# A change to a kernel

A Trainium2 kernel in raw Bass. Each change is traced through the code before it is run; then its result is given, and at the end why.

## The inputs

From the reference program:

~~~python
D_MODEL = 1024
BATCH = 1
SEQ = 512
DEPTH = 2
MEM_LEN = 256
N_EVEN = (DEPTH + 1) // 2
N_ODD = DEPTH // 2
MIX_WIDTH = D_MODEL
EPS = 1e-6
Q_BLOCK = 128
HGRN_DIM = 128
HGRN_WIDTH = MIX_WIDTH // 2
HGRN_HEADS = HGRN_WIDTH // HGRN_DIM
HGRN_CHUNK = 64
DIFF_WIDTH = MIX_WIDTH - HGRN_WIDTH
DIFF_HEADS = 4
DIFF_V_DIM = DIFF_WIDTH // DIFF_HEADS
DIFF_QK_DIM = DIFF_V_DIM // 2
FOX_WIDTH = MIX_WIDTH // 2
FOX_HEADS = 8
FOX_DIM = FOX_WIDTH // FOX_HEADS
CONV_CH = MIX_WIDTH - FOX_WIDTH
CONV_WIDTH = 31
XATTN_HEADS = 4
XATTN_DIM = D_MODEL // XATTN_HEADS
D_FF = 2816
EVEN_IN = 4 * HGRN_WIDTH + 3 * DIFF_WIDTH
EVEN_SPLITS = [HGRN_WIDTH, 2 * HGRN_WIDTH, 3 * HGRN_WIDTH, 4 * HGRN_WIDTH,
               4 * HGRN_WIDTH + DIFF_WIDTH, 4 * HGRN_WIDTH + 2 * DIFF_WIDTH]
ODD_IN = 3 * FOX_WIDTH + FOX_HEADS + 2 * CONV_CH
ODD_SPLITS = [FOX_WIDTH, 2 * FOX_WIDTH, 3 * FOX_WIDTH, 3 * FOX_WIDTH + FOX_HEADS,
              3 * FOX_WIDTH + FOX_HEADS + CONV_CH]
~~~

The reference program's inputs, by name, type and shape:

~~~text
x: float32 [1, 512, 1024]
mem: float32 [1, 256, 1024]
ffn_norm_pre: float32 [2, 2, 1024]
ffn_norm_post: float32 [2, 2, 1024]
ffn_w_gate: float32 [2, 2, 1024, 2816]
ffn_w_up: float32 [2, 2, 1024, 2816]
ffn_w_down: float32 [2, 2, 2816, 1024]
mix_norm_pre: float32 [2, 1024]
mix_norm_post: float32 [2, 1024]
even_w_in: float32 [1, 1024, 3584]
even_w_out: float32 [1, 1024, 1024]
hgrn_lb_logits: float32 [1, 512]
hgrn_norm_g: float32 [1, 512]
diff_lambda: float32 [1, 4, 64]
diff_norm_g: float32 [1, 512]
odd_w_in: float32 [1, 1024, 2568]
odd_w_out: float32 [1, 1024, 1024]
fox_f_bias: float32 [1, 8]
conv_w: float32 [1, 31, 512]
conv_b: float32 [1, 512]
conv_ln_g: float32 [1, 512]
conv_ln_b: float32 [1, 512]
xattn_norm_pre: float32 [2, 1024]
xattn_norm_post: float32 [2, 1024]
mem_norm_g: float32 [2, 1024]
xattn_w_q: float32 [2, 1024, 1024]
xattn_w_kv: float32 [2, 1024, 2048]
xattn_w_o: float32 [2, 1024, 1024]
~~~

## The kernel

This version passes the check below. Parts that the changes do not touch are left out, as marked.

~~~python
import math
from collections import Counter
import numpy as np
import concourse.bass as bass
from concourse import mybir
D = 1024
SEQ = 512
MEM = 256
FF = 2816
DEPTH = 2
assert (DEPTH + 1) // 2 == 1
P = 128
KT = D // P
# ... lines 14 to 19 stand in the diff
SPLIT_SLOTS = 4
LOOKAHEAD = 3
# ... lines 22 to 24 left out
CONV_T = 4
# ... lines 26 to 30 left out
def stages():
    out = []
    def ffn(l, j):
        for n, (g0, ng) in enumerate(FF_PASSES):
            out.append(("gate_up", l, (j, n), ng, KT // PK))
            out.append(("down", l, (j, n), 2, ng))
# ... lines 37 to 44 stand in the diff
    return out
EVEN_COLS = [("a_f", 512), ("a_q", 0), ("a_g", 1536), ("a_i", 1024), ("b_q", 2048), ("b_k", 2560), ("b_v", 3072)]
ODD_COLS = [("d_a", 1544), ("d_g", 2056), ("c_f", 1536), ("c_q", 0), ("c_k", 512), ("c_v", 1024)]
TOKEN_MAJOR = ("a_i", "b_v", "c_v")
# ... lines 49 to 53 left out
def build(nc, A, out):
    f32, f32r, bf16, i8 = mybir.dt.float32, mybir.dt.float32r, mybir.dt.bfloat16, mybir.dt.int8
    ALU, ACT, AX = mybir.AluOpType, mybir.ActivationFunctionType, mybir.AxisListType
    MUL, ADD, SUB = ALU.mult, ALU.add, ALU.subtract
    LAM_INIT = 0.8 - 0.6 * math.exp(-0.3 * 0)
    FLOAT = 4
    top = [(int(nc.sbuf_base) + 511) // 512 * 512]
    def place(name, shape, dt=f32, at=None, size=FLOAT):
        n = (int(np.prod(shape[1:])) * size + 31) // 32 * 32
        if at is None:
            at = top[0]
            top[0] += n
        assert at + n <= nc.sbuf_usable_end, (name, at + n - nc.sbuf_usable_end)
        return nc.alloc_sbuf_tensor_at(name, shape, dt, offset=at)
    NB = 4 * SEQ
# ... lines 69 to 71 left out
    x_at = top[0]
    xhi = place("xhi", [P, KT, SEQ], f32r)
    xlo = place("xlo", [P, KT, SEQ], f32r)
    raw = place("raw", [P, RAW_SLOTS, PK, GC])
    whi = place("whi", [P, SPLIT_SLOTS, PK, GC], f32r)
    wlo = place("wlo", [P, SPLIT_SLOTS, PK, GC], f32r)
    memT = place("memT", [P, KT, MEM])
    ring_at = top[0]
    ring = place("ring", [P, 4, SEQ])
    rsb = place("rsb", [P, SEQ])
# ... lines 82 to 100 left out
    at = lambda n: w_at + n * FLOAT
# ... lines 102 to 105 left out
    level_f = place("level_f", [P, P], f32, at(3712))
    head_sel_f = place("head_sel_f", [FOX_HEADS, FOX_HEADS, P], f32, at(3840))
# ... lines 108 to 114 stand in the diff
    up = place("up", [P, 2, SEQ], f32, at(13312))
    a_b = place("a_b", [P, 4, SEQ], f32, at(0))
    a_k = place("a_k", [P, 4, SEQ], f32, at(NB))
    a_q = place("a_q", [P, 4, SEQ], f32, at(2 * NB))
    a_g = place("a_g", [P, 4, SEQ], f32, at(3 * NB))
    a_v = place("a_v", [P, TT, SEQ], f32, at(4 * NB))
    b_q = place("b_q", [P, 4, SEQ], f32, at(5 * NB))
    b_k = place("b_k", [P, 4, SEQ], f32, at(6 * NB))
    b_v = place("b_v", [P, TT, SEQ], f32, at(7 * NB))
    alibi = place("alibi", [4, SEQ], f32r, at(8 * NB))
    soft = place("soft", [P, 4, SEQ], f32, y_at)
    logf = place("logf", [P, 4, SEQ], f32, y_at + NB * FLOAT)
# ... lines 127 to 134 stand in the diff
    UN = CONV_T * (U0 + SEQ)
    u = place("u", [P, CONV_T, U0 + SEQ], f32, at(0))
    sg = place("sg", [P, CONV_T, SEQ], f32, at(UN))
    conv = place("conv", [P, CONV_T, SEQ], f32, at(UN + NB))
    c_q = place("c_q", [P, 4, SEQ], f32, at(UN + 2 * NB))
    c_k = place("c_k", [P, 4, SEQ], f32, at(UN + 3 * NB))
    c_v = place("c_v", [P, TT, SEQ], f32, at(UN + 4 * NB))
# ... lines 142 to 152 stand in the diff
    def sem(name):
        return nc.alloc_semaphore(name)
    x_loaded, mem_loaded, rows_loaded, small_loaded, stored = map(sem, (
        "x_loaded", "mem_loaded", "rows_loaded", "small_loaded", "stored"))
    raw_full = [sem(f"raw_full{i}") for i in range(RAW_SLOTS)]
    hi_made, lo_made, pieces_used = map(sem, ("hi_made", "lo_made", "pieces_used"))
    bank_free = [sem("even_banks_free"), sem("odd_banks_free")]
    vector_step, scalar_step, pool_step = map(sem, ("vector_step", "scalar_step", "pool_step"))
    consts_ready, tables_ready, vec_ready, mem_squared, mem_scaled, memT_ready, lam_exp = map(sem, (
        "consts_ready", "tables_ready", "vec_ready", "mem_squared", "mem_scaled", "memT_ready", "lam_exp"))
    transposed = sem("transposed")
    h_ready, xhi_ready, xlo_ready, m_hi_ready, m_lo_ready = map(sem, (
        "h_ready", "xhi_ready", "xlo_ready", "m_hi_ready", "m_lo_ready"))
    h_squared, h_added, h_summed, ring_squared, ring_summed = map(sem, (
        "h_squared", "h_added", "h_summed", "ring_squared", "ring_summed"))
    var_ready, rstd_ready, diag_ready, spread_ready, spread_used = map(sem, (
        "var_ready", "rstd_ready", "diag_ready", "spread_ready", "spread_used"))
    gate_scaled, up_scaled, gate_silu, product_ready, mid_hi_ready, mid_lo_ready = map(sem, (
        "gate_scaled", "up_scaled", "gate_silu", "product_ready", "mid_hi_ready", "mid_lo_ready"))
    y_tile_done, y_ready, proj_ready, v_ready, y_mixed = map(sem, ("y_tile_done", "y_ready", "proj_ready", "v_ready", "y_mixed"))
    scores_ready, negmax_ready, exp_done, probs_ready = map(sem, (
# ... lines 174 to 180 stand in the diff
        "decay_ready", "cross_ready", "cross_scores", "cross_copied", "cum_ready", "cum_hi_ready", "cum_lo_ready"))
    sigmoid_ready, conv_ready, conv_summed, conv_centred, conv_scaled = map(sem, (
        "sigmoid_ready", "conv_ready", "conv_summed", "conv_centred", "conv_scaled"))
    y_silu = sem("y_silu")
# ... lines 185 to 191 stand in the diff
    def straight(kind, ng):
# ... lines 193 to 200 left out
        return kind in ("even_in", "odd_in", "xq") or (kind == "gate_up" and arg[1] == 0)
    def gain_of(kind, l, arg):
        return {"even_in": MIX_PRE, "odd_in": MIX_PRE, "xq": X_PRE}[kind] + l * KT if kind != "gate_up" else \
            FFN_PRE + (2 * l + arg[0]) * KT
    def ends_sublayer(kind, arg):
        return kind in ("mix_out", "xo") or (kind == "down" and arg[1] == 1)
# ... lines 207 to 211 left out
    class Engine:
# ... lines 213 to 216 left out
        def run(self, ins, s=None, n=1):
            s = self.chain if s is None else s
            self.made[s.name] += n
            ins.then_inc(s, n)
            self.last = (s, self.made[s.name])
        def own(self):
            self.eng.wait_ge(*self.last)
        def await_(self, s, n=1):
            self.seen[s.name] += n
            self.eng.wait_ge(s, self.seen[s.name])
        def release_banks(self):
            self.eng.wait_ge(*self.last).then_inc(bank_free[self.group % 2], 1)
        def group_done(self):
            self.eng.wait_ge(pieces_used, self.piece + SPLIT_SLOTS)
# ... lines 231 to 233 left out
    def _(sp):
        sp.dma_start(x_in[:], A["x"][0].rearrange("(t p) d -> p t d", p=P)).then_inc(x_loaded, 16)
        r = 0
        for name in ("ffn_norm_pre", "ffn_norm_post", "mix_norm_pre", "mix_norm_post",
                     "xattn_norm_pre", "xattn_norm_post"):
            src = A[name]
            src = src.rearrange("l j (k p) -> (l j k) p", p=P) if len(src.shape) == 3 else \
                src.rearrange("l (k p) -> (l k) p", p=P)
            sp.dma_start(rows[r:r + src.shape[0], 0, :], src).then_inc(rows_loaded, 16)
            r += src.shape[0]
        r = 0
        for name in ("mem_norm_g", "hgrn_norm_g", "diff_norm_g", "conv_b", "conv_ln_g", "conv_ln_b"):
            src = A[name].rearrange("l (k p) -> (l k) p", p=P)
            sp.dma_start(rows[r:r + src.shape[0], 1, :], src).then_inc(rows_loaded, 16)
            r += src.shape[0]
        sp.dma_start(rows[0:CONV_W * CONV_T, 2, :],
                     A["conv_w"][0].rearrange("w (c p) -> (w c) p", p=P)).then_inc(rows_loaded, 16)
        sp.dma_start(mem_in[:], A["mem"][0].rearrange("(t p) d -> p t d", p=P)).then_inc(mem_loaded, 16)
        sp.dma_start(lam_in[:], A["diff_lambda"].broadcast_to([P, 4, 64])).then_inc(small_loaded, 16)
        with nc.allow_non_contiguous_dma("eight biases, one to a partition"):
            sp.dma_start(fbias[:, 0:1], A["fox_f_bias"].rearrange("o h -> h o")).then_inc(small_loaded, 16)
        def load(base, g, halves):
            slot = base % RAW_SLOTS
            sp.wait_ge(lo_made, base + 1 + 4 * g)
            for dst, src in halves(slot):
                sp.dma_start(dst, src).then_inc(raw_full[slot], 16)
        def two_rows(w, k0, c0):
            def halves(slot):
                for i in range(2):
                    yield raw[:, slot, i, :], w[(k0 + i) * P:(k0 + i + 1) * P, c0:c0 + GC]
            return halves
        def gate_and_up(l, j, kp, c0):
            def halves(slot):
                for i, name in enumerate(("ffn_w_gate", "ffn_w_up")):
# ... lines 268 to 273 stand in the diff
                src = w.rearrange("(k p) n -> p k n", p=P)
                for i in range(2):
                    yield dst[:, 4 * i:4 * i + 4, :], src[:, 4 * i:4 * i + 4, c0:c0 + P]
            return halves
        piece = 0
        for kind, l, arg, ng, np_ in STAGES:
            if kind == "gate_up":
# ... lines 281 to 292 left out
                continue
            for g in range(ng):
                for kp in range(group_pieces(kind, g, np_)):
# ... lines 296 to 301 stand in the diff
                        name, c0 = ODD_COLS[g]
                        w = A["odd_w_in"][l // 2]
# ... lines 304 to 310 stand in the diff
        assert piece == total_pieces
# ... lines 312 to 316 left out
    def _(pool):
        E = Engine(pool, pool_step)
# ... lines 319 to 340 left out
        E.run(g.affine_select(out=causal_neg[:], in_=causal_neg[:], compare_op=ALU.is_ge, fill=NEG, base=0,
                              pattern=[[-1, P]], channel_multiplier=1))
# ... lines 343 to 380 left out
        for kind, l, arg, ng, np_ in STAGES:
# ... lines 382 to 411 left out
    def _(act):
        E = Engine(act, scalar_step)
        a = nc.scalar.activation
        def split(base, g=0):
            slot = base % RAW_SLOTS
            act.wait_ge(raw_full[slot], 32 * (base // RAW_SLOTS + 1) + 32 * g)
            act.wait_ge(pieces_used, base + 1 + 4 * g)
            a(flat(whi[:, slot]), flat(raw[:, slot]), ACT.Copy).then_inc(hi_made, 1)
# ... lines 420 to 423 left out
        def open_input(gain):
            for k in range(KT):
                E.await_(h_ready)
                E.run(a(xhi[:, k, :], h[:, k, :], ACT.Copy, scale=vec[:, gain + k:gain + k + 1]), xhi_ready)
                E.run(a(y[:, k, :], h[:, k, :], ACT.Square), h_squared)
            split(E.piece + LOOKAHEAD)
# ... lines 430 to 434 left out
        def input_hi(k, ready=None):
            if ready is not None:
                E.await_(ready)
            E.run(a(xhi[:, k, :], y[:, k, :], ACT.Copy), xhi_ready)
        def input_from_y():
            for k in range(KT):
# ... lines 441 to 451 stand in the diff
                    if i >= 2:
                        act.wait_ge(probsT_ready, t0 + i - 1)
                    nk = nk_of(i)
                    for m in range(2):
# ... lines 456 to 473 stand in the diff
                E.own()
# ... lines 475 to 478 left out
        for p in range(LOOKAHEAD):
            split(p)
        mids = 0
# ... lines 482 to 496 stand in the diff
                        if not (skip_split and kp == 0):
                            split(base + kp + LOOKAHEAD, g)
# ... lines 499 to 501 left out
                    a(mid_hi[:, tile, :], up[:], ACT.Copy).then_inc(mid_hi_ready, 1)
# ... lines 503 to 515 left out
            for g in range(straight(kind, ng)):
# ... lines 517 to 523 left out
                if kind in ("mix_out", "xo", "down"):
# ... lines 525 to 528 left out
                    else:
                        E.seen[y_ready.name] += 4
                elif name in TOKEN_MAJOR:
                    dst = {"a_i": a_v, "b_v": b_v, "c_v": c_v}[name]
# ... lines 533 to 542 stand in the diff
                    if name == "a_f":
                        E.run(a(a_k[:], a_b[:], ACT.Sigmoid, scale=-1.0))
                        E.run(a(soft[:], a_b[:], ACT.Abs))
# ... lines 546 to 562 left out
            if kind == "even_in":
                base, done = E.piece, LOOKAHEAD
# ... lines 565 to 578 left out
                E.await_(proj_ready, 2)
# ... lines 580 to 585 left out
                E.run(a(tile_decay[:], a_b[:].rearrange("p h (t j) -> p h t j", j=P)[:, :, :, P - 1], ACT.Exp),
                      decay_ready)
                E.await_(level_diff)
# ... lines 589 to 594 stand in the diff
                for k in range(4):
                    square_into_ring(y[:, k, :])
                def meanwhile(i):
                    if i >= TT + 1 and (i - TT - 1) % TT == 0:
                        E.own()
                        square_into_ring(y[:, 4 + (i - TT - 1) // TT, :])
# ... lines 601 to 613 stand in the diff
                for c in range(CONV_T):
                    E.await_(conv_scaled)
                    E.run(a(y[:, 4 + c, :], conv[:, c, :], ACT.Silu, scale=vec[:, LN_G + c:LN_G + c + 1],
# ... lines 617 to 626 left out
    def _(dve):
        E = Engine(dve, vector_step)
        v = nc.vector
        def split(base, g=0):
            slot = base % RAW_SLOTS
            dve.wait_ge(hi_made, base + 1 + 4 * g)
            v.tensor_tensor(flat(wlo[:, slot]), flat(raw[:, slot]), flat(whi[:, slot]).bitcast(f32),
                            SUB).then_inc(lo_made, 1)
# ... lines 635 to 653 left out
        def input_lo(k, gain=None):
# ... lines 655 to 657 left out
            else:
                E.run(v.scalar_tensor_tensor(out=xlo[:, k, :], in0=h[:, k, :], scalar=vec[:, gain + k:gain + k + 1],
                                             in1=xhi[:, k, :].bitcast(f32), op0=MUL, op1=SUB), xlo_ready)
        def memory_lo(l):
            for k in range(KT):
# ... lines 663 to 669 stand in the diff
            E.await_(rstd_ready)
# ... lines 671 to 673 left out
            for k in range(KT):
# ... lines 675 to 679 left out
                if k >= 1 and next_gain is not None:
# ... lines 681 to 688 stand in the diff
                    nk = nk_of(i)
                    E.run(v.tensor_reduce(out=negmax[:, i % 2, :], in_=PS[:, 2 * (i % 2):2 * (i % 2) + 2, 0:nk],
                                          axis=AX.X, op=ALU.max, negate=True))
                    E.own()
                    E.run(v.tensor_scalar(negmax[:, i % 2, :], negmax[:, i % 2, :], scale, None, MUL), negmax_ready)
                if meanwhile is not None:
                    meanwhile(i)
                if i >= 1:
                    j = (i - 1) % 2
                    nk = nk_of(i - 1)
                    E.await_(exp_done, 2)
                    E.run(v.reciprocal(recip[:, j, :], rowsum[:, j, :]))
                    E.own()
                    p0, p1 = probs[:, j, 0, 0:nk], probs[:, j, 1, 0:nk]
                    if differential:
                        E.run(v.tensor_scalar(p1, p1, recip[:, j, 1:2], lam[:, 6:7], MUL, MUL))
                        E.own()
                        E.run(v.scalar_tensor_tensor(out=p0, in0=p0, scalar=recip[:, j, 0:1], in1=p1,
                                                     op0=MUL, op1=ADD), probs_ready)
# ... lines 708 to 713 stand in the diff
        E.run(v.tensor_reduce(out=lam[:, 0:2], in_=lam_in[:, 0:4:2, :], axis=AX.X, op=ADD), lam_exp)
# ... lines 715 to 752 left out
        def convolve(n):
            for _ in range(n):
                next(conv_left, None)
# ... lines 756 to 760 left out
        for n_stage, (kind, l, arg, ng, np_) in enumerate(STAGES):
            base_piece = E.piece
            stats = from_h(kind, arg)
            other = 4 * ((E.group + 1) % 2)
            if kind == "gate_up":
                def body(base, g, n, tile, with_stats=False, bank=0):
# ... lines 767 to 772 left out
                    dve.wait_ge(pieces_used, base + 4 + SPLIT_SLOTS + 4 * g)
# ... lines 774 to 776 left out
                    v.tensor_tensor(gate[:], PS[:, bank:bank + 2, :],
                                    rsb[:].unsqueeze(1).broadcast_to([P, 2, SEQ]), MUL).then_inc(gate_scaled, 1)
                    if started:
                        dve.wait_ge(mid_lo_ready, n - 1)
                    v.tensor_tensor(up[:], PS[:, bank + 2:bank + 4, :],
                                    rsb[:].unsqueeze(1).broadcast_to([P, 2, SEQ]), MUL).then_inc(up_scaled, 1)
                    dve.wait_ge(up_scaled, n).then_inc(bank_free[bank // 4], 1)
                    dve.wait_ge(mid_hi_ready, n)
                    v.tensor_tensor(mid_lo[:, tile, :], up[:], mid_hi[:, tile, :].bitcast(f32),
                                    SUB).then_inc(mid_lo_ready, 1)
# ... lines 787 to 795 left out
                E.last = (mid_lo_ready, mids)
# ... lines 797 to 804 stand in the diff
            for g in range(straight(kind, ng)):
# ... lines 806 to 815 left out
                if kind in ("down", "mix_out", "xo"):
# ... lines 817 to 819 left out
                    for c in range(4):
# ... lines 821 to 823 left out
                        elif by_tile:
                            E.group_done()
                        if kind == "down" and arg[1] == 1:
                            E.run(v.tensor_tensor(y[:, k, :], PS[:, bank + c, :], y[:, k, :], ADD), y_ready)
# ... lines 828 to 834 stand in the diff
                    E.run(v.tensor_tensor(c_z[:, 0, :], PS[0:FOX_HEADS, bank, :], rsb[0:FOX_HEADS, :], MUL))
                    E.release_banks()
                    E.run(v.tensor_scalar(c_z[:, 0, :], c_z[:, 0, :], fbias[:, 0:1], None, ADD), proj_ready)
# ... lines 838 to 845 left out
                    E.await_(cum_hi_ready)
# ... lines 847 to 861 stand in the diff
                        E.run(v.scalar_tensor_tensor(out=logf[:], in0=a_b[:], scalar=0.0, in1=soft[:],
                                                     op0=ALU.min, op1=SUB))
# ... lines 864 to 873 left out
            if kind == "even_in":
                E.run(v.memset(scoresT[:], 0.0))
                base, done = E.piece, LOOKAHEAD
# ... lines 877 to 890 left out
                def halves(t, L):
                    t = t.rearrange("p (b r j) -> p b r j", r=2, j=L)
                    return t[:, :, 0, :], t[:, :, 1, :]
                def level_sub(n):
                    L = LEVELS[n]
# ... lines 896 to 903 left out
                def level_mul(n):
                    L = LEVELS[n]
# ... lines 906 to 963 left out
                def meanwhile(i):
# ... lines 965 to 972 left out
                    if i - 1 in SPREAD_AT:
# ... lines 974 to 976 left out
                        c = 4 * k if k < 4 else 0
# ... lines 978 to 985 stand in the diff
                variance(PS[:, other, 0:2 * TT], HEAD, 2 * TT)
# ... lines 987 to 989 left out
                    scale_head(6 + n, other + 1 + n)
# ... lines 991 to 997 stand in the diff
                E.own()
# ... lines 999 to 1011 left out
            if kind == "xq":
                attention(8, lambda i: MEM, 0.0625, False)
# ... lines 1014 to 1020 stand in the diff
                E.await_(transposed)
                E.run(v.tensor_copy(x_in[:, t, i * 512:(i + 1) * 512], PS[:, 2 * t + i, :]), y_mixed)
    @block.tensor
# ... lines 1024 to 1033 stand in the diff
                last = mm(PS[:, bank, t * P:(t + 1) * P], ones[:], diag[:, t, :], start=True, stop=True)
            E.run(last, spread_ready)
        def column_sums(bank, c0, tile, start, stop):
# ... lines 1037 to 1044 left out
        def wait_banks(group):
            if group >= 2:
                pe.wait_ge(bank_free[group % 2], group // 2)
# ... lines 1048 to 1054 stand in the diff
                if i >= 2:
                    pe.wait_ge(exp_done, e0 + 2 * (i - 1))
                E.run(qk(i), scores_ready)
            scores(0)
            scores(1)
            for i in range(n_steps):
                bl = blocks(i)
                E.await_(probs_ready, len({m for m, _ in bl}))
                if i >= 1:
                    pe.wait_ge(probsT_copied, c0 + i)
                for n, (m, kt) in enumerate(bl):
                    last = nc.tensor.transpose(blocks_of(4, 6)[:, n, :], probs[:, i % 2, m, kt * P:(kt + 1) * P],
                                               ident[:])
# ... lines 1068 to 1079 stand in the diff
            pe.wait_ge(exp_done, e0 + 2 * n_steps)
            pe.wait_ge(o_copied, o0 + n_steps)
        def weights(base, g=0):
            pe.wait_ge(lo_made, base + 1 + RAW_SLOTS + 4 * g)
        def feature_major(slot, kp, n_kp, bank, src_hi, src_lo, k_of, n=SEQ):
            for i in range(PK):
                k = k_of(kp, i)
                for c in range(4):
                    cols = slice(c * P, (c + 1) * P)
                    last = three(PS[:, bank + c, 0:n], whi[:, slot, i, cols], wlo[:, slot, i, cols],
                                 src_hi[:, k, :], src_lo[:, k, :], kp + i == 0, kp == n_kp - 1 and i == PK - 1)
            return last
        def last_piece(slot, kp, bank, src_hi, src_lo, k_of):
            for c in range(4):
                cols = slice(c * P, (c + 1) * P)
# ... lines 1095 to 1101 left out
        def token_major(slot, kp, n_kp, bank, src_hi, src_lo, tiles):
            for i in range(PK):
                k = 2 * kp + i
                for t in range(tiles):
                    toks = slice(t * P, (t + 1) * P)
                    last = three(PS[:, bank + t, :], src_hi[:, k, toks], src_lo[:, k, toks],
                                 whi[:, slot, i, :], wlo[:, slot, i, :], kp + i == 0,
                                 kp == n_kp - 1 and i == PK - 1)
            return last
# ... lines 1111 to 1131 left out
        E.await_(mem_scaled, MT)
# ... lines 1133 to 1137 left out
        pe.wait_ge(transposed, E.made[transposed.name]).then_inc(pieces_used, SPLIT_SLOTS)
        E.await_(memT_ready)
# ... lines 1140 to 1150 stand in the diff
                    for kp in range(4):
                        weights(base + kp, g)
# ... lines 1153 to 1155 left out
                        slot = (base + kp) % SPLIT_SLOTS
                        feature_major(slot, kp, 4, bank, xhi, xlo, lambda a_, b_: 2 * a_ + b_).then_inc(pieces_used, 1)
# ... lines 1158 to 1178 left out
            for g in range(straight(kind, ng)):
                wait_banks(E.group)
                if kind == "mix_out" and l % 2 == 0 and g == 1:
                    pe.wait_ge(head_scaled, KT)
# ... lines 1183 to 1186 left out
                for kp in range(n_kp):
                    weights(E.piece)
                    slot = E.piece % SPLIT_SLOTS
                    by_tile = ends_sublayer(kind, arg) and g == 1 and kp == n_kp - 1
                    if kind == "down":
# ... lines 1192 to 1201 stand in the diff
                            forget_gates(slot, bank) if name == "c_f" else \
                            token_major(slot, kp, 4, bank, xhi, xlo, TT) if name in TOKEN_MAJOR else \
                            feature_major(slot, kp, 4, bank, xhi, xlo, lambda a_, b_: 2 * a_ + b_)
                    last.then_inc(pieces_used, 1)
# ... lines 1206 to 1228 left out
            if kind == "even_in":
                base = E.piece
# ... lines 1231 to 1233 left out
                def b_piece(p):
# ... lines 1235 to 1238 left out
                    slot = (base + p) % SPLIT_SLOTS
                    last = token_major(slot, kp, 4, b_bank, xhi, xlo, TT) if g == 2 else \
                        feature_major(slot, kp, 4, b_bank, xhi, xlo, lambda a_, b_: 2 * a_ + b_)
                    last.then_inc(pieces_used, 1)
# ... lines 1243 to 1285 left out
                E.await_(o_copied)
                def qk(i):
                    hd, qb = i // TT, i % TT
# ... lines 1289 to 1296 left out
                def pv(i, o):
                    hd, qb = i // TT, i % TT
                    for kt in range(qb + 1):
                        last = mm(o[:, 0:P], b_v[:, kt, hd * P:(hd + 1) * P], even_probs[1][:, kt, :],
                                  start=kt == 0, stop=kt == qb)
                    return last
                def meanwhile(i):
# ... lines 1304 to 1306 left out
                    if i in (6, 10):
                        pe.wait_ge(head_scaled, 4 if i == 6 else 5)
                        square_sums(5, 0)
                    if i in SPREAD_AT:
                        k = SPREAD_AT.index(i)
# ... lines 1312 to 1318 stand in the diff
                E.await_(cum_lo_ready)
                def qk(i):
                    pair, qb = i // TT, i % TT
# ... lines 1322 to 1331 left out
                def pv(i, o):
                    pair, qb = i // TT, i % TT
                    for m in range(2):
                        c = (2 * pair + m) * 64
                        for kt in range(qb + 1):
# ... lines 1337 to 1343 stand in the diff
                E.run(last, conv_summed)
# ... lines 1345 to 1350 left out
            if kind == "xq":
                for q in range(2):
                    wait_banks(E.group + q)
                def qk(i):
                    pair, qb = i // TT, i % TT
# ... lines 1356 to 1362 stand in the diff
                    pair = i // TT
                    for m in range(2):
                        for half in range(2):
# ... lines 1366 to 1372 stand in the diff
        pe.wait_ge(h_ready, KT * (1 + 4 * DEPTH))
# ... lines 1374 to 1396 left out
~~~

## The check

Each version is built for the chip and then run in the instruction-level simulator with its race detector on. The run must end, and the outputs must be finite and agree with the reference within bounds. A version can fail by a data race, a semaphore race, a deadlock, NaN or inf, wrong values, a read of memory that it has not written, or a refusal by the build. The simulator fills memory that was never written with NaN and refuses most reads of bytes that still belong to an earlier tile.

## Change 1, to the kernel above

~~~diff
--- before.py
+++ after.py
@@ -14,6 +14,7 @@
 TT = SEQ // P
 MT = MEM // P
 EPS = 1e-6
+KV_GROUPS = 2 * D // 256
 GC = 512
 PK = 2
 RAW_SLOTS = 4
@@ -37,8 +38,8 @@
     for l in range(DEPTH):
         ffn(l, 0)
         out.append(("even_in", l, None, 7, 4) if l % 2 == 0 else ("odd_in", l, None, 6, 4))
+        out.append(("kv", l, None, KV_GROUPS, 2))
         out.append(("mix_out", l, None, 2, 4))
-        out.append(("kv", l, None, 4, 4))
         out.append(("xq", l, None, 2, 4))
         out.append(("xo", l, None, 2, 4))
         ffn(l, 1)
@@ -108,7 +109,7 @@
     position = place("position", [4, SEQ], f32, at(4864))
     slope = place("slope", [4, 8], f32, at(5376))
     x_in = place("x_in", [P, TT, D], f32, y_at)
-    square_sum = place("square_sum", [P, SEQ], f32, at(7 * NB + SEQ))
+    square_sum = place("square_sum", [P, SEQ], f32, at(11520))
     mid_hi = place("mid_hi", [P, 12, SEQ], f32r, at(0))
     mid_lo = place("mid_lo", [P, 12, SEQ], f32r, at(6144))
     gate = place("gate", [P, 2, SEQ], f32, at(12288))
@@ -127,8 +128,8 @@
     cross = place("cross", [P, 24, P], f32, y_at)
     lv = place("lv", [P, 2, 4 * SEQ], f32, y_at)
     scoresT = place("scoresT", [P, 16, P], f32, ring_at)
-    kd2 = place("kd2", [P, 4, 2, P], f32, x_at + 3 * NB * FLOAT)
-    kd3 = place("kd3", [P, 4, P], f32, x_at + (3 * NB + 1024) * FLOAT)
+    kd2 = place("kd2", [P, 4, 2, P], f32, x_at + 2 * NB * FLOAT)
+    kd3 = place("kd3", [P, 4, P], f32, x_at + (2 * NB + 1024) * FLOAT)
     even_probs = place("even_probs", [P, 2, 2, SEQ], f32, at(0)), place("even_probsT", [P, 2 * TT, P], f32, at(NB))
     x_probs = place("probs", [P, 2, 2, SEQ], f32, x_at), place("probsT", [P, 2 * TT, P], f32, x_at + NB * FLOAT)
     U0 = CONV_W - 1
@@ -142,11 +143,11 @@
     c_z = place("c_z", [FOX_HEADS, 3, SEQ], f32, at(UN + 5 * NB))
     cum_hi = place("cum_hi", [FOX_HEADS, SEQ], f32r, at(UN + 5 * NB + 1536))
     cum_lo = place("cum_lo", [FOX_HEADS, SEQ], f32r, at(UN + 5 * NB + 2048))
-    m_hi = place("m_hi", [P, KT, MEM], f32r, at(0))
-    m_lo = place("m_lo", [P, KT, MEM], f32r, at(NB))
-    x_k = place("x_k", [P, KT, MEM], f32, at(2 * NB))
-    x_v = place("x_v", [P, MT, D], f32, at(3 * NB))
-    x_q = place("x_q", [P, KT, SEQ], f32, at(4 * NB))
+    m_hi = [place(f"m_hi{n}", [P, KT, MEM], f32r, x_at + c * NB * FLOAT) for n, c in enumerate((1, 2))]
+    m_lo = place("m_lo", [P, KT, MEM], f32r, x_at + 3 * NB * FLOAT)
+    x_k = [place(f"x_k{n}", [P, KT, MEM], f32, at(c)) for n, c in enumerate((2 * NB, UN + 5 * NB + 2560))]
+    x_v = [place(f"x_v{n}", [P, MT, D], f32, at(c)) for n, c in enumerate((4 * NB, UN))]
+    x_q = [place(f"x_q{n}", [P, KT, SEQ], f32, at(c)) for n, c in enumerate((5 * NB, UN + NB))]
     PS = nc.alloc_psum_tensor("ps", [P, 8, 512], f32)
     flat = lambda t: t.rearrange("p a b -> p (a b)")
     blocks_of = lambda b0, b1: PS[:, b0:b1, :].rearrange("p a (b j) -> p (a b) j", j=P)
@@ -174,7 +175,7 @@
         "scores_ready", "negmax_ready", "exp_done", "probs_ready"))
     probsT_ready, probsT_copied, o_ready, o_copied = map(sem, (
         "probsT_ready", "probsT_copied", "o_ready", "o_copied"))
-    head_scaled = sem("head_scaled")
+    head_scaled, kv_copied = sem("head_scaled"), sem("kv_copied")
     softplus_ready, level_diff, level_exp, level_ready, level_scores, level_merged = map(sem, (
         "softplus_ready", "level_diff", "level_exp", "level_ready", "level_scores", "level_merged"))
     decay_ready, cross_ready, cross_scores, cross_copied, cum_ready, cum_hi_ready, cum_lo_ready = map(sem, (
@@ -185,7 +186,8 @@
     STAGES = stages()
     total_pieces = sum(ng * n for _, _, _, ng, n in STAGES) - 3 * (DEPTH // 2)
     SPREAD_AT = [2, 3, 4, 5, 8, 12]
-    HI_AT = [n + 4 for n in SPREAD_AT]
+    HI_AT = [n + 4 for n in SPREAD_AT[:4]]
+    KV_PIECES = 2 * KV_GROUPS
     A_GROUPS = 4
     def b_pieces(n):
         return min(2 + 3 * n // 2, 12)
@@ -268,6 +270,13 @@
                     w = A[name][l, j].rearrange("(k p) n -> p k n", p=P)
                     yield raw[:, slot, :, i * 256:(i + 1) * 256], w[:, 2 * kp:2 * kp + 2, bass.ds(c0, 256)]
             return halves
+        def four_rows(w, k0, c0):
+            def halves(slot):
+                dst = raw[:, slot].rearrange("p a (b n) -> p (a b) n", n=256)
+                src = w.rearrange("(k p) n -> p k n", p=P)
+                for i in range(0, 4, 2):
+                    yield dst[:, i:i + 2, :], src[:, k0 + i:k0 + i + 2, c0:c0 + 256]
+            return halves
         def forget_rows(w, c0):
             def halves(slot):
                 dst = raw[:, slot].rearrange("p a (b n) -> p (a b) n", n=P)
@@ -296,6 +305,8 @@
                     if kind == "down":
                         j, n = arg
                         src = two_rows(A["ffn_w_down"][l, j], 2 * FF_PASSES[n][0] + 2 * kp, g * GC)
+                    elif kind == "kv":
+                        src = four_rows(A["xattn_w_kv"][l], 4 * kp, g * 256)
                     elif kind == "even_in":
                         src = two_rows(A["even_w_in"][l // 2], 2 * kp, EVEN_COLS[g][1])
                     elif kind == "odd_in":
@@ -304,7 +315,7 @@
                         src = forget_rows(w, c0) if name == "c_f" else two_rows(w, 2 * kp, c0)
                     else:
                         w = {"mix_out": A["even_w_out" if l % 2 == 0 else "odd_w_out"][l // 2],
-                             "kv": A["xattn_w_kv"][l], "xq": A["xattn_w_q"][l], "xo": A["xattn_w_o"][l]}[kind]
+                             "xq": A["xattn_w_q"][l], "xo": A["xattn_w_o"][l]}[kind]
                         src = two_rows(w, 2 * kp, g * GC)
                     load(piece, 0, src)
                     piece += 1
@@ -441,11 +452,12 @@
                 input_hi(k)
         def memory_input(l):
             for k in range(KT):
-                E.run(a(m_hi[:, k, :], memT[:, k, :], ACT.Copy,
+                E.run(a(m_hi[l % 2][:, k, :], memT[:, k, :], ACT.Copy,
                         scale=vec[:, MEM_G + l * KT + k:MEM_G + l * KT + k + 1]), m_hi_ready)
-        def attention(n_steps, nk_of, scale, n_blocks, o_copy, buffers=x_probs, meanwhile=None):
+        def attention(n_steps, nk_of, scale, n_blocks, o_copy, buffers=x_probs, meanwhile=None, kv_layer=None):
             probs, probsT = buffers
             t0, o0 = E.seen[probsT_ready.name], E.seen[o_ready.name]
+            base = E.piece
             for i in range(n_steps + 2):
                 if i < n_steps:
                     E.await_(negmax_ready)
@@ -456,18 +468,29 @@
                         E.run(a(probs[:, i % 2, m, 0:nk], PS[:, 2 * (i % 2) + m, 0:nk], ACT.Exp,
                                 bias=negmax[:, i % 2, m:m + 1], scale=scale,
                                 accum_out=rowsum[:, i % 2, m:m + 1]), exp_done)
+                if kv_layer is not None and 1 <= i <= KV_PIECES:
+                    split(base + i + LOOKAHEAD - 1)
+                if i >= 2:
+                    E.await_(o_ready)
+                    dst, src = o_copy(i - 2)
+                    E.run(a(dst, src, ACT.Copy), o_copied)
                 if 1 <= i <= n_steps:
                     E.await_(probsT_ready)
                     if i >= 2:
                         act.wait_ge(o_ready, o0 + i - 1)
                     n = n_blocks(i - 1)
                     E.run(a(probsT[:, 0:n, :], blocks_of(4, 6)[:, 0:n, :], ACT.Copy), probsT_copied)
-                if i >= 2:
-                    E.await_(o_ready)
-                    dst, src = o_copy(i - 2)
-                    E.run(a(dst, src, ACT.Copy), o_copied)
+                if kv_layer is not None:
+                    if 2 <= i <= KV_PIECES and i % 2 == 0:
+                        g = i // 2 - 1
+                        act.wait_ge(pieces_used, base + i + SPLIT_SLOTS)
+                        k = x_k[kv_layer % 2][:, 2 * g:2 * g + 2, :] if g < 4 else \
+                            x_v[kv_layer % 2][:, :, (g - 4) * 256:(g - 3) * 256]
+                        E.run(a(k, PS[:, 7, :].rearrange("p (a n) -> p a n", n=256), ACT.Copy), kv_copied)
                 if meanwhile is not None:
                     meanwhile(i)
+            if kv_layer is not None:
+                E.piece += KV_PIECES
         act.wait_ge(mem_loaded, 16)
         for t in range(MT):
             if t:
@@ -482,15 +505,10 @@
         for kind, l, arg, ng, np_ in STAGES:
             base_piece = E.piece
             early = from_h(kind, arg)
-            if early and kind != "xq":
+            if kind == "kv":
+                continue
+            if early:
                 open_input(gain_of(kind, l, arg))
-            if kind == "mix_out":
-                memory_input(l)
-            if kind == "kv":
-                open_input(gain_of("xq", l, None))
-                early = True
-            if kind == "xq":
-                early = False
             if kind == "gate_up":
                 def body(base, g, n, tile, skip_split=False):
                     for kp in range(4):
@@ -533,10 +551,6 @@
                     E.group_done()
                     for t in range(TT):
                         E.run(a(dst[:, t, :], PS[:, bank + t, :], ACT.Copy, scale=rstd_in[:, t:t + 1]), v_ready)
-                    E.release_banks()
-                elif kind == "kv" and g >= 2:
-                    E.group_done()
-                    E.run(a(x_v[:, :, (g - 2) * GC:(g - 1) * GC], PS[:, bank:bank + MT, :], ACT.Copy), v_ready)
                     E.release_banks()
                 else:
                     E.await_(proj_ready)
@@ -589,6 +603,7 @@
                 E.run(a(lv[:, 1, :], lv[:, 1, :], ACT.Exp), decay_ready)
                 E.await_(cross_scores)
                 E.run(a(cross[:], blocks_of(0, 6), ACT.Copy), cross_copied)
+                memory_input(l)
                 E.await_(o_ready)
                 E.run(a(y[:, 0:4, :], PS[:, 0:4, :], ACT.Copy), o_copied)
                 E.own()
@@ -601,13 +616,17 @@
                     if i in HI_AT:
                         input_hi(HI_AT.index(i), y_mixed)
                 attention(16, lambda i: (i % TT + 1) * P, 0.125, lambda i: i % TT + 1,
-                          lambda i: (y[:, 4 + i // TT, i % TT * P:(i % TT + 1) * P], PS[:, 6 + i % 2, 0:P]),
-                          even_probs, meanwhile)
+                          lambda i: (y[:, 4 + i // TT, i % TT * P:(i % TT + 1) * P], PS[:, 6, 0:P]),
+                          even_probs, meanwhile, l)
+                E.group_done()
                 for k in range(len(HI_AT), KT):
                     input_hi(k, y_mixed)
             if kind == "odd_in":
+                E.group_done()
+                memory_input(l)
                 attention(16, lambda i: (i % TT + 1) * P, 0.125, lambda i: 2 * (i % TT + 1),
-                          lambda i: (y[:, i // TT, i % TT * P:(i % TT + 1) * P], PS[:, 6 + i % 2, 0:P]))
+                          lambda i: (y[:, i // TT, i % TT * P:(i % TT + 1) * P], PS[:, 6, 0:P]),
+                          kv_layer=l)
                 for c in range(CONV_T):
                     E.await_(conv_centred)
                     square_into_ring(conv[:, c, :])
@@ -663,7 +682,7 @@
                 E.await_(m_hi_ready)
                 c = MEM_G + l * KT + k
                 E.run(v.scalar_tensor_tensor(out=m_lo[:, k, :], in0=memT[:, k, :], scalar=vec[:, c:c + 1],
-                                             in1=m_hi[:, k, :].bitcast(f32), op0=MUL, op1=SUB), m_lo_ready)
+                                             in1=m_hi[l % 2][:, k, :].bitcast(f32), op0=MUL, op1=SUB), m_lo_ready)
         def close_sublayer(kind, l, arg, bank, next_gain):
             E.await_(ring_summed, 8)
             variance(PS[:, bank, 0:TT], D, TT)
@@ -681,8 +700,9 @@
                     input_lo(k - 1, next_gain)
             if next_gain is not None:
                 input_lo(KT - 1, next_gain)
-        def attention(n_steps, nk_of, scale, differential, buffers=x_probs, meanwhile=None):
+        def attention(n_steps, nk_of, scale, differential, buffers=x_probs, meanwhile=None, with_kv=False):
             probs, _ = buffers
+            base = E.piece
             for i in range(n_steps + 1):
                 if i < n_steps:
                     E.await_(scores_ready)
@@ -708,6 +728,10 @@
                     else:
                         E.run(v.tensor_scalar(p0, p0, recip[:, j, 0:1], None, MUL), probs_ready)
                         E.run(v.tensor_scalar(p1, p1, recip[:, j, 1:2], None, MUL), probs_ready)
+                if with_kv and i >= 1:
+                    split(base + i + LOOKAHEAD - 1)
+            if with_kv:
+                E.piece += KV_PIECES
         dve.wait_ge(small_loaded, 32)
         E.run(v.tensor_tensor(lam_in[:, 0:4:2, :], lam_in[:, 0:4:2, :], lam_in[:, 1:4:2, :], MUL))
         E.own()
@@ -797,8 +821,8 @@
                 E.piece += 4 * ng
                 E.group += ng
                 continue
-            if kind == "mix_out":
-                memory_lo(l)
+            if kind == "kv":
+                continue
             first_bank = 4 * (E.group % 2)
             if kind == "odd_in":
                 E.run(v.memset(u[:, :, 0:U0], 0.0))
@@ -828,7 +852,7 @@
                         else:
                             E.run(v.tensor_copy(y[:, k, :], PS[:, bank + c, :]), y_ready)
                     E.release_banks()
-                elif name in TOKEN_MAJOR or (kind == "kv" and g >= 2):
+                elif name in TOKEN_MAJOR:
                     pass
                 elif name == "c_f":
                     E.group_done()
@@ -847,15 +871,11 @@
                     E.run(v.tensor_tensor(cum_lo[:], c_z[:, 0, :], cum_hi[:].bitcast(f32), SUB), cum_lo_ready)
                 else:
                     E.group_done()
-                    if kind == "kv":
-                        E.run(v.tensor_copy(x_k[:, 4 * g:4 * g + 4, :], PS[:, bank:bank + 4, 0:MEM]), proj_ready)
-                    else:
-                        dst = {"a_f": a_b, "a_q": a_q, "a_g": a_g, "b_q": b_q, "b_k": b_k, "d_g": sg,
-                               "c_q": c_q, "c_k": c_k}.get(name)
-                        dst = dst[:] if dst is not None else u[:, :, U0:] if name == "d_a" else \
-                            x_q[:, 4 * g:4 * g + 4, :]
-                        E.run(v.tensor_tensor(dst, PS[:, bank:bank + 4, :],
-                                              rsb[:].unsqueeze(1).broadcast_to([P, 4, SEQ]), MUL), proj_ready)
+                    dst = {"a_f": a_b, "a_q": a_q, "a_g": a_g, "d_g": sg, "c_q": c_q, "c_k": c_k}.get(name)
+                    dst = dst[:] if dst is not None else u[:, :, U0:] if name == "d_a" else \
+                        x_q[l % 2][:, 4 * g:4 * g + 4, :]
+                    E.run(v.tensor_tensor(dst, PS[:, bank:bank + 4, :],
+                                          rsb[:].unsqueeze(1).broadcast_to([P, 4, SEQ]), MUL), proj_ready)
                     E.release_banks()
                     if name == "a_f":
                         E.await_(softplus_ready)
@@ -978,8 +998,10 @@
                         make_diag(rstd[:, c:c + 4])
                     if i - 2 in HI_AT:
                         input_lo(HI_AT.index(i - 2))
-                attention(16, lambda i: (i % TT + 1) * P, 0.125, True, even_probs, meanwhile)
-                for k in range(sum(n + 2 <= 16 for n in HI_AT), len(HI_AT)):
+                memory_lo(l)
+                attention(16, lambda i: (i % TT + 1) * P, 0.125, True, even_probs, meanwhile, True)
+                E.group_done()
+                for k in range(len(HI_AT), 6):
                     input_lo(k)
                 other = 4 * ((E.group + 1) % 2)
                 E.await_(ring_summed, 2)
@@ -991,7 +1013,9 @@
                 for n in range(2):
                     input_lo(6 + n)
             if kind == "odd_in":
-                attention(16, lambda i: (i % TT + 1) * P, 0.125, False, x_probs, lambda i: convolve(2))
+                E.group_done()
+                memory_lo(l)
+                attention(16, lambda i: (i % TT + 1) * P, 0.125, False, x_probs, lambda i: convolve(2), True)
                 convolve(CONV_T * CONV_W)
                 E.await_(conv_summed)
                 E.run(v.tensor_scalar(var[:, 0:TT], PS[:, 0, 0:TT], 1.0 / (CONV_T * P), None, MUL))
@@ -1014,7 +1038,7 @@
                 for k in range(KT):
                     input_lo(k)
             if ends_sublayer(kind, arg):
-                nxt = next(((k2, l2, a2) for k2, l2, a2, _, _ in STAGES[n_stage + 1:] if k2 != "kv"), None)
+                nxt = next(((k2, l2, a2) for k2, l2, a2, _, _ in STAGES[n_stage + 1:]), None)
                 close_sublayer(kind, l, arg, first_bank, gain_of(*nxt) if nxt else None)
         for t in range(TT):
             for i in range(2):
@@ -1024,10 +1048,32 @@
     def _(pe):
         E = Engine(pe, None)
         mm = nc.tensor.matmul
-        def three(out_ap, lh, ll, rh, rl, start, stop):
-            mm(out_ap, lh, rl, start=start, stop=False)
-            mm(out_ap, ll, rh, start=False, stop=False)
-            return mm(out_ap, lh, rh, start=False, stop=stop)
+        def three(out_ap, lh, ll, rh, rl, start, stop, skip_group_check=False):
+            mm(out_ap, lh, rl, start=start, stop=False, skip_group_check=skip_group_check)
+            mm(out_ap, ll, rh, start=False, stop=False, skip_group_check=skip_group_check)
+            return mm(out_ap, lh, rh, start=False, stop=stop, skip_group_check=skip_group_check)
+        def kv_piece(l, base, i):
+            g, kp = divmod(i, 2)
+            weights(base + i)
+            if kp == 0:
+                if g:
+                    E.await_(kv_copied)
+                else:
+                    E.seen[m_lo_ready.name] += KT
+                    pe.wait_ge(m_lo_ready, E.seen[m_lo_ready.name])
+            slot = (base + i) % SPLIT_SLOTS
+            wh, wl = [t[:, slot].rearrange("p a (b n) -> p (a b) n", n=256) for t in (whi, wlo)]
+            for j in range(4):
+                k = 4 * kp + j
+                for c in range(2):
+                    cols = slice(c * P, (c + 1) * P)
+                    w_parts = (wh[:, j, cols], wl[:, j, cols]) if g < 4 else (wh[:, j, :], wl[:, j, :])
+                    m_parts = (m_hi[l % 2][:, k, :], m_lo[:, k, :]) if g < 4 else \
+                        (m_hi[l % 2][:, k, cols], m_lo[:, k, cols])
+                    parts = w_parts + m_parts if g < 4 else m_parts + w_parts
+                    last = three(PS[:, 7, c * 256:(c + 1) * 256], *parts, k == 0 and c == 0, k == KT - 1 and c == 1,
+                                 skip_group_check=True)
+            last.then_inc(pieces_used, 1)
         def spread(bank):
             E.await_(diag_ready)
             for t in range(TT):
@@ -1048,7 +1094,7 @@
             if unread[group % 2]:
                 E.await_(spread_used)
                 unread[group % 2] = False
-        def attention(n_steps, qk, blocks, pv, buffers=x_probs, meanwhile=None):
+        def attention(n_steps, qk, blocks, pv, buffers=x_probs, meanwhile=None, kv_layer=None):
             probs, _ = buffers
             e0, c0, o0 = E.seen[exp_done.name], E.seen[probsT_copied.name], E.seen[o_copied.name]
             def scores(i):
@@ -1068,12 +1114,18 @@
                 E.run(last, probsT_ready)
                 if i + 2 < n_steps:
                     scores(i + 2)
+                if kv_layer is not None:
+                    kv_piece(kv_layer, E.piece, i)
                 if meanwhile is not None:
                     meanwhile(i)
                 pe.wait_ge(probsT_copied, c0 + i + 1)
-                if i >= 2:
-                    pe.wait_ge(o_copied, o0 + i - 1)
-                E.run(pv(i, PS[:, 6 + i % 2, :]), o_ready)
+                n_banks = 1 if kv_layer is not None else 2
+                if i >= n_banks:
+                    pe.wait_ge(o_copied, o0 + i + 1 - n_banks)
+                E.run(pv(i, PS[:, 6 + i % n_banks, :]), o_ready)
+            if kv_layer is not None:
+                E.piece += KV_PIECES
+                E.await_(kv_copied)
             E.seen[exp_done.name] = e0 + 2 * n_steps
             E.seen[probsT_copied.name] = c0 + n_steps
             E.seen[o_copied.name] = o0 + n_steps
@@ -1140,11 +1192,11 @@
         mids = 0
         for kind, l, arg, ng, np_ in STAGES:
             stats = from_h(kind, arg)
-            if kind != "kv" and (stats or kind in ("mix_out", "xo")):
+            if kind == "kv":
+                continue
+            if stats or kind in ("mix_out", "xo"):
                 E.seen[xlo_ready.name] += KT
             x_ready = E.seen[xlo_ready.name] - KT
-            if kind == "kv":
-                E.seen[m_lo_ready.name] += KT
             if kind == "gate_up":
                 def body(base, g, group, n, with_stats=False):
                     bank = 4 * (group % 2)
@@ -1192,10 +1244,6 @@
                         pe.wait_ge(mid_lo_ready, m0 + kp + 1)
                         last = last_piece(slot, kp, bank, mid_hi, mid_lo, lambda a_, b_: 2 * a_ + b_) if by_tile else \
                             feature_major(slot, kp, n_kp, bank, mid_hi, mid_lo, lambda a_, b_: 2 * a_ + b_)
-                    elif kind == "kv":
-                        pe.wait_ge(m_lo_ready, E.seen[m_lo_ready.name])
-                        last = feature_major(slot, kp, 4, bank, m_hi, m_lo, lambda a_, b_: 2 * a_ + b_, MEM) \
-                            if g < 2 else token_major(slot, kp, 4, bank, m_hi, m_lo, MT)
                     else:
                         pe.wait_ge(xlo_ready, x_ready + (KT if name == "c_f" else 2 * kp + 2))
                         last = last_piece(slot, kp, bank, xhi, xlo, lambda a_, b_: 2 * a_ + b_) if by_tile else \
@@ -1312,7 +1360,7 @@
                         if k:
                             pe.wait_ge(head_scaled, k)
                         spread(5)
-                attention(16, qk, lambda i: [(0, kt) for kt in range(i % TT + 1)], pv, even_probs, meanwhile)
+                attention(16, qk, lambda i: [(0, kt) for kt in range(i % TT + 1)], pv, even_probs, meanwhile, l)
             if kind == "odd_in":
                 for q in range(2):
                     wait_banks(E.group + q)
@@ -1337,7 +1385,8 @@
                             last = mm(o[64 * m:64 * m + 64, 0:P], c_v[:, kt, c:c + 64],
                                       x_probs[1][:, m * (qb + 1) + kt, :], start=kt == 0, stop=kt == qb)
                     return last
-                attention(16, qk, lambda i: [(m, kt) for m in range(2) for kt in range(i % TT + 1)], pv)
+                attention(16, qk, lambda i: [(m, kt) for m in range(2) for kt in range(i % TT + 1)], pv,
+                          kv_layer=l)
                 E.await_(conv_ready, CONV_T)
                 for c in range(CONV_T):
                     last = column_sums(0, 0, conv[:, c, :], c == 0, c == CONV_T - 1)
@@ -1356,7 +1405,7 @@
                     for m in range(2):
                         for kt in range(2):
                             ft = 2 * (2 * pair + m) + kt
-                            last = mm(PS[:, 2 * (i % 2) + m, 0:MEM], x_q[:, ft, qb * P:(qb + 1) * P], x_k[:, ft, :],
+                            last = mm(PS[:, 2 * (i % 2) + m, 0:MEM], x_q[l % 2][:, ft, qb * P:(qb + 1) * P], x_k[l % 2][:, ft, :],
                                       start=kt == 0, stop=kt == 1)
                     return last
                 def pv(i, o):
@@ -1366,7 +1415,7 @@
                             n = 2 * m + half
                             c = (4 * pair + n) * P
                             for kt in range(MT):
-                                last = mm(o[:, n * P:(n + 1) * P], x_v[:, kt, c:c + P], x_probs[1][:, 2 * m + kt, :],
+                                last = mm(o[:, n * P:(n + 1) * P], x_v[l % 2][:, kt, c:c + P], x_probs[1][:, 2 * m + kt, :],
                                           start=kt == 0, stop=kt == MT - 1)
                     return last
                 attention(8, qk, lambda i: [(m, kt) for m in range(2) for kt in range(MT)], pv)
~~~

### Trace

**Step 1, the diff in order.**
- `KV_GROUPS` = 8. The `kv` stage becomes (8 groups, 2 pieces) and moves directly after `even_in`/`odd_in`.
- `square_sum` moves to word 11520. `kd2` and `kd3` move from x_at+3NB to x_at+2NB.
- `m_hi` (two copies) and `m_lo` move into the xhi/xlo bytes. `x_k`, `x_v` and `x_q` get one copy per layer parity.
- New semaphore `kv_copied`. `HI_AT` shrinks to 4 entries. `KV_PIECES` = 16.
- SP gains `four_rows`.
- ACT attention gains `split`, has its o copy moved earlier, and gains a copy from bank 7. Its kv stage handling goes, and `memory_input` is called in the mixers.
- DVE attention gains `split`; the kv branches go; `memory_lo` is called in the mixers; the leftover `input_lo` range changes; `nxt` loses its filter.
- PE gains `kv_piece` on bank 7 and one pv bank (6) when kv runs. Its kv stage goes.

**Step 2, piece accounting.** Old: 4 groups of 4; new: 8 of 2. Both give 16. SP walks STAGES, so kv pieces follow the mixer's, and PE, ACT and DVE each do `E.piece += KV_PIECES` inside mixer attention. The printed code after the even attention shows no later piece increment, so the mixer's own count must precede it. `four_rows` yields i=0,2, two DMAs, 32 counts, as ACT's `32 * (base // RAW_SLOTS + 1)` expects. The slot is [P,2,512] viewed as [P,4,256], and PE views it the same way with k = 4*kp+j. Counts and layout agree.

**Step 3, split pipeline.** Before attention, pieces through base+2 are split (LOOKAHEAD 3). ACT step i splits base+i+2: i=1 gives base+3, i=16 gives base+18, which is the state required at E.piece = base+16. The wait `pieces_used >= base+i+3`, with the initial 4, means piece base+i-2 is used, the same slot mod 4. PE uses that piece at its step i-2. DVE splits the same pieces for i=1..16.

**Step 4, is there a deadlock?**
- PE step 0: transposes, scores(2), then `kv_piece(0)`, needing lo of base (present) and m_lo_ready. It then waits for probsT_copied 1.
- ACT step 1: exp(1), split(base+3) with its slot already free, probsT copy 0. DVE step 1 makes probs(0) before its split, so PE step 0 is not held by that split.
- ACT step 2: split(base+4) needs kv_piece(0), done. o copy(0) needs pv(0), done. probsT copy(1) needs PE's step 1 transposes, which need probs(1) from DVE step 2, made after exp(1). The kv copy then needs base+6, i.e. kv_piece(1), which PE issues before waiting on probsT_copied 2.
- PE step 2: kv_piece(2) takes kv_copied 1, made in ACT step 2, which needs nothing from PE step 2.
- Middle, step 8: kv_piece(8) needs lo base+8 (DVE step 6) and kv_copied 4 (ACT step 8, needing kv_piece(7)). ACT step 8 needs negmax(8), after DVE step 7, whose split needs ACT step 7's split.
- Last: ACT i=16 waits for base+20, met by kv_piece(15). ACT i=17 copies o(15).

PE awaits kv_copied for g=1..7 and once at the end, 8 in all; ACT makes 8. The waits resolve. The bodies of the even `meanwhile` callbacks are partly left out, but kv_piece(i)'s own waits need only earlier steps plus ACT step i.

**Step 5, one pv bank.** `n_banks` = 1: pv(i) waits `o_copied >= o0+i`, that is o copies 0..i-1. ACT reads `PS[:, 6, 0:P]`. Step 1 waits for o copy 0, made in ACT step 2 ahead of probsT copy(1). Had the copy stayed later, pv still would follow. Ordered.

**Step 6, does moving the o copy weaken `E.own()` in the even meanwhile?** At i=5, 9, 13 the last run is the probsT copy, issued after the o copy. The Trainium skill gives ScalarE a strict FIFO, and the wait sits on the later instruction's completion. At i=17 the last run is the o copy itself. Holds.

**Step 7, bank 7.** Could an earlier reader still hold it at kv_piece(0)? PE waits for m_lo_ready, which follows DVE's earlier work and, through m_hi_ready, ACT's earlier work, including evacuation of bank 7. Even attention uses at most 4 probsT blocks (bank 4) with spread on 5; odd uses 4 and 5. Scores use 0 to 3. Bank 7 is kv's alone, and kv_copied guards reuse.

**Step 8, accumulation.** `start` only for k=0, c=0; `stop` at k=7, c=1. The Trainium skill's PSUM page says a first_mm clears the whole 2 KiB bank's bits and later matmuls overwrite where clear. So columns 256..511 at c=1, k=0 overwrite, then accumulate; c=0 is not cleared again. Two groups open with two starts would have failed; this form has one. For g<4, lhs is a weight column block and rhs is m [P,256], giving x_k[2g+c]. For g>=4, lhs is a token block and rhs is w, giving x_v[:, c, (g-4)*256:]. Both copies are [P,2,256].

**Step 9, x-region aliasing (NB = 2048 words).** xhi is 0..2NB, xlo 2NB..4NB.
- Even: m_hi[0] is xhi k 4..7, m_lo xlo k 4..7. During attention `HI_AT` writes only k 0..3. Pieces k 4..7 follow `E.group_done()`, which counts the kv pieces; DVE's input_lo 4, 5 also follow its own.
- memory_input follows the cross_scores wait; how PE places the last b pieces before that is left out.
- kd2/kd3 now cover xlo k 0..2 rather than 4..6. Those k's are last read at an earlier b piece, so a guard sufficient for the old place covers the new. input_lo(0) comes at step 8, long after the cross work.
- Odd: m_hi[1] 2NB..3NB, m_lo 3NB..4NB; x_probs ends at 1.5NB. Both engines take group_done first.

**Step 10, w-region aliasing.**
- Even: x_k 4096..6144 (a_q), x_v 8192..10240 (a_v), both needed only before o_ready; a_g at 6144 and b_q/b_k/b_v from 10240 stay. Even probs end at 3072.
- Odd: x_k[1] 14968..17016 starts where cum_lo ends (UN = 2168). x_v[1] 2168..4216 is sg, written from i=10; the read of sg is in left-out lines, and DVE program order through lo_made would put it first if it lies at or before the convolution's start. x_q[1] 4216..8312 overlays conv and c_q, dead by xq.
- x_k[1] ends 120 words past alibi's end (16896). What lies after w_at is left out, and the growth is at most 480 bytes.

**Step 11, square_sum 11520..12032.** At xq, it misses x_k/x_v of both layers. It lies in x_q[0] and in mid_lo tiles 10 and 11, which are written only after rsb, hence after the sum is read. The old place would have hit x_k[1].

**Step 12, removed waits.** proj_ready and bank releases of kv go on both sides, and ACT's v_ready signals of kv go too. E.group skips four on each engine, keeping parity. ACT's xq now opens normally, with its `open_input` split. `nxt` after mix_out is xq directly. The b_q/b_k names dropped from DVE's dict are beyond `A_GROUPS = 4`.

**Step 13, forecast.** No fault followed to its end. The riskiest access is kv reading m_hi/m_lo inside xhi/xlo; `E.group_done()` after attention closes it. Residual doubt: sg's reader and the end of the w region. A pass is expected.

Verdict before the run: it passes the check (chance of passing: 75 in 100).

### Result

The version passed the check.

## Why change 1 passed

A near version deadlocked:

~~~text
DeadlockException: Deadlock detected!
simulate(): machine quiescent with 40 timeline(s) still parked — deadlock:
  core 0 I-10304: parked on SemWait { wait: SyncWait { sync_type: semaphore, id: 154, ant_name: Some("probs_ready"), wait_mode: sem_ge_imm, wait_value: Some(1), wait_reg: None }, receive_overhead_ns: 29 }
  core 0 I-1864: parked on SemWait { wait: SyncWait { sync_type: semaphore, id: 135, ant_name: Some("var_ready"), wait_mode: sem_ge_imm, wait_value: Some(5), wait_reg: None }, receive_overhead_ns: 35 }
[cut]
~~~

From that version to this one:

~~~diff
--- before.py
+++ after.py
@@ -469,4 +469,6 @@
                                 bias=negmax[:, i % 2, m:m + 1], scale=scale,
                                 accum_out=rowsum[:, i % 2, m:m + 1]), exp_done)
+                if kv_layer is not None and 1 <= i <= KV_PIECES:
+                    split(base + i + LOOKAHEAD - 1)
                 if i >= 2:
                     E.await_(o_ready)
@@ -480,6 +482,4 @@
                     E.run(a(probsT[:, 0:n, :], blocks_of(4, 6)[:, 0:n, :], ACT.Copy), probsT_copied)
                 if kv_layer is not None:
-                    if 1 <= i <= KV_PIECES:
-                        split(base + i + LOOKAHEAD - 1)
                     if 2 <= i <= KV_PIECES and i % 2 == 0:
                         g = i // 2 - 1
@@ -712,6 +712,4 @@
                     E.own()
                     E.run(v.tensor_scalar(negmax[:, i % 2, :], negmax[:, i % 2, :], scale, None, MUL), negmax_ready)
-                if with_kv and i >= 1:
-                    split(base + i + LOOKAHEAD - 1)
                 if meanwhile is not None:
                     meanwhile(i)
@@ -731,4 +729,6 @@
                         E.run(v.tensor_scalar(p0, p0, recip[:, j, 0:1], None, MUL), probs_ready)
                         E.run(v.tensor_scalar(p1, p1, recip[:, j, 1:2], None, MUL), probs_ready)
+                if with_kv and i >= 1:
+                    split(base + i + LOOKAHEAD - 1)
             if with_kv:
                 E.piece += KV_PIECES
~~~

The change interleaves weight splits with attention, so in each step DVE waits on ACT for `exp_done` and again for `hi_made`, while ACT waits on DVE for `negmax_ready` and, through PE, for the probs. The weakest place is where those splits sit.

In the near version, DVE ran `split(base + i + LOOKAHEAD - 1)` before making probs(i-1). At i=1 that split waits for `hi_made` of piece base+3. ACT made that piece only after its probsT copy, which waits on `probsT_ready`. PE signals that after transposes that begin with `E.await_(probs_ready, ...)`, and DVE had yet to make probs(0). The cycle is DVE split, ACT probsT copy, PE transposes, DVE probs.

The message fits: I-10304 is parked on `probs_ready` at value 1, likely PE's first attention step. I-1864, on `var_ready` at 5, is likely a wait further downstream.

The passing version breaks the cycle at both ends. ACT splits right after the exponentials, ahead of `E.await_(probsT_ready)`. DVE splits after `probs_ready` is signalled. By the printed waits either move alone would open this cycle; not run. Each queue issues in order, so a wait placed ahead of a signal withholds it.

On a chip. No chip run of this version is shown, and a pass in the simulator leaves that open.

The trace in hindsight. The forecast was right. Step 4 decided it: "DVE step 1 makes probs(0) before its split" is one of the two orders that the deadlocked version had reversed, and it also places ACT's split directly after exp(1).

One step overreaches: step 13 lets `E.group_done()` after attention close the kv reads, but the printed odd branch has it only before attention. There `m_hi` and `m_lo` lie in xlo, and DVE's `E.await_(conv_summed)` is the printed wait that follows PE's kv matmuls. Recounted: 8 `kv_copied` signals against 7 waits plus the final one, base+6 for kv_piece(1), 14968 for `x_k[1]`, and 120 words past `alibi`.

Step 6 infers that the o copy has finished from a strict FIFO and a later completion; the skill page states the FIFO, not that inference. Steps 9, 10 and 11 lean partly on left-out lines: the late b pieces, the reader of `sg`, the end of the w region, and the users of `square_sum`. The pass settles the space doubt and, in the simulator, the others.

To carry over. When extra work is interleaved into a loop shared by several in-order queues, check for each added wait whether its producer, on its own queue, sits behind a wait for a signal that this queue issues only later. Trace the first trip through all the queues.
